# Reordering of the projection stream: the first gate-A tiles move into the V/G block product, and the retention and attention schedule is retimed

A Trainium2 kernel in Tile, reviewed for correctness before it was run.

## The reference

~~~python
import math
import jax, jax.numpy as jnp
from jax import lax
import numpy as np
D_MODEL = 1024
BATCH = 1
SEQ = 512
DEPTH = 2
GRID_W = 64
NA_HEADS = 8
NA_HEAD_DIM = 64
NA_WIN_ROWS = 8
NA_WIN_COLS = 16
NA_W = NA_HEADS * NA_HEAD_DIM
RET_HEADS = 4
RET_QK_DIM = 128
RET_V_DIM = 256
RET_CHUNK = 128
RET_QK_W = RET_HEADS * RET_QK_DIM
RET_V_W = RET_HEADS * RET_V_DIM
ROPE_BASE = 10000.0
IN_SIZES = (NA_W, NA_W, NA_W, RET_QK_W, RET_QK_W, RET_V_W, RET_V_W, D_MODEL, D_MODEL)
IN_SPLITS = tuple(int(s) for s in np.cumsum(IN_SIZES)[:-1])
D_IN = int(sum(IN_SIZES))
D_FF = 2816
CONV_W = 3
PLE_DIM = 256
LN_EPS = 1e-5
GN_EPS = 1e-6
DEEPNORM_ALPHA = (2.0 * DEPTH) ** 0.25
DEEPNORM_BETA = (8.0 * DEPTH) ** -0.25
kernel_name = "hybrid_na2d_retention_deepnorm_encoder"
def layer_norm(x, g, b):
    xf = x.astype(jnp.float32)
    mu = jnp.mean(xf, axis=-1, keepdims=True)
    var = jnp.mean(jnp.square(xf - mu), axis=-1, keepdims=True)
    y = (xf - mu) * lax.rsqrt(var + LN_EPS) * g.astype(jnp.float32) + b.astype(jnp.float32)
    return y.astype(x.dtype)
def rotary(x, pos):
    half = x.shape[-1] // 2
    inv = ROPE_BASE ** (-jnp.arange(half, dtype=jnp.float32) / half)
    ang = pos[:, None] * inv[None, :]
    cos, sin = jnp.cos(ang), jnp.sin(ang)
    x1, x2 = x[..., :half].astype(jnp.float32), x[..., half:].astype(jnp.float32)
    return jnp.concatenate([x1 * cos - x2 * sin, x2 * cos + x1 * sin], axis=-1).astype(x.dtype)
def neighbourhood_attention(q, k, v, rpb):
    B, T, H, dh = q.shape
    rows = T // GRID_W
    wr = min(NA_WIN_ROWS, rows)
    scale = dh ** -0.5
    q_g = q.reshape(B, rows, GRID_W, H, dh).transpose(1, 0, 3, 2, 4)
    k_g = k.reshape(B, rows, GRID_W, H, dh).transpose(0, 3, 1, 2, 4)
    v_g = v.reshape(B, rows, GRID_W, H, dh).transpose(0, 3, 1, 2, 4)
    cols = np.arange(GRID_W)
    col_start = np.clip(cols - NA_WIN_COLS // 2, 0, GRID_W - NA_WIN_COLS)
    col_idx = col_start[:, None] + np.arange(NA_WIN_COLS)[None, :]
    col_off = col_idx - cols[:, None] + (NA_WIN_COLS - 1)
    def row_step(args):
        r, q_row = args
        rs = jnp.clip(r - wr // 2, 0, rows - wr)
        k_rows = lax.dynamic_slice_in_dim(k_g, rs, wr, axis=2)
        v_rows = lax.dynamic_slice_in_dim(v_g, rs, wr, axis=2)
        k_win = jnp.take(k_rows, col_idx, axis=3)
        v_win = jnp.take(v_rows, col_idx, axis=3)
        s = jnp.einsum('bhcd,bhrckd->bhcrk', q_row, k_win).astype(jnp.float32) * scale
        row_off = rs + jnp.arange(wr) - r + (NA_WIN_ROWS - 1)
        bias = jnp.take(rpb[:, row_off], col_off, axis=2)
        s = s + bias.transpose(0, 2, 1, 3)[None].astype(jnp.float32)
        pr = jax.nn.softmax(s.reshape(B, H, GRID_W, wr * NA_WIN_COLS), axis=-1)
        pr = pr.reshape(B, H, GRID_W, wr, NA_WIN_COLS).astype(v.dtype)
        return jnp.einsum('bhcrk,bhrckd->bhcd', pr, v_win)
    out = lax.map(row_step, (jnp.arange(rows), q_g))
    return out.transpose(1, 0, 3, 2, 4).reshape(B, T, H * dh)
def retention_dir(q, k, v, gamma, include_diag):
    B, H, T, dk = q.shape
    dv = v.shape[-1]
    C = RET_CHUNK
    n = T // C
    qc = q.reshape(B, H, n, C, dk)
    kc = k.reshape(B, H, n, C, dk)
    vc = v.reshape(B, H, n, C, dv)
    log_g = jnp.log(gamma)
    i = np.arange(C)
    diff = i[:, None] - i[None, :]
    mask = (diff >= 0) if include_diag else (diff > 0)
    dpos = np.maximum(diff, 0).astype(np.float32)
    decay_in = jnp.where(mask[None], jnp.exp(log_g[:, None, None] * dpos[None]), 0.0)
    s = jnp.einsum('bhnid,bhnjd->bhnij', qc, kc) * decay_in[None, :, None]
    inner = jnp.einsum('bhnij,bhnje->bhnie', s, vc)
    zeta = jnp.exp(log_g[:, None] * (C - 1 - i).astype(np.float32))
    xi = jnp.exp(log_g[:, None] * (i + 1).astype(np.float32))
    chunk_decay = jnp.exp(log_g * C)
    kv = jnp.einsum('bhnjd,bhnje->nbhde', kc * zeta[None, :, None, :, None], vc)
    def body(S, kv_c):
        return S * chunk_decay[None, :, None, None] + kv_c, S
    S0 = jnp.zeros((B, H, dk, dv), kv.dtype)
    _, S_prev = lax.scan(body, S0, kv)
    cross = jnp.einsum('bhnid,nbhde->bhnie', qc, S_prev) * xi[None, :, None, :, None]
    return (inner + cross).reshape(B, H, T, dv)
def bidirectional_retention(q, k, v, g, decay_f, decay_b):
    B, T, H, dk = q.shape
    pos = jnp.arange(T, dtype=jnp.float32)
    qh = rotary(q.transpose(0, 2, 1, 3), pos)
    kh = rotary(k.transpose(0, 2, 1, 3), pos) * (dk ** -0.5)
    vh = v.reshape(B, T, H, RET_V_DIM).transpose(0, 2, 1, 3)
    gam_f = jax.nn.sigmoid(decay_f.astype(jnp.float32))
    gam_b = jax.nn.sigmoid(decay_b.astype(jnp.float32))
    fwd = retention_dir(qh, kh, vh, gam_f, True)
    bwd = jnp.flip(retention_dir(jnp.flip(qh, 2), jnp.flip(kh, 2), jnp.flip(vh, 2), gam_b, False), 2)
    o = (fwd + bwd).astype(jnp.float32)
    mu = jnp.mean(o, axis=-1, keepdims=True)
    var = jnp.mean(jnp.square(o - mu), axis=-1, keepdims=True)
    o = ((o - mu) * lax.rsqrt(var + GN_EPS)).astype(v.dtype)
    o = o.transpose(0, 2, 1, 3).reshape(B, T, H * RET_V_DIM)
    return jax.nn.silu(g) * o
def conv_glu_ffn(x, w_up, conv_w, conv_b, w_down):
    h = x @ w_up
    hp = jnp.pad(h, ((0, 0), (1, 1), (0, 0)))
    h = hp[:, :-2] * conv_w[0] + hp[:, 1:-1] * conv_w[1] + hp[:, 2:] * conv_w[2] + conv_b
    a, b = jnp.split(h, 2, axis=-1)
    return (jax.nn.gelu(a) * b) @ w_down
def setup_inputs(seed: int = 0) -> dict:
    key = jax.random.key(seed)
    ks = jax.random.split(key, 20)
    f32 = jnp.float32
    nrm = lambda k, shape: jax.random.normal(k, shape, f32)
    beta = DEEPNORM_BETA
    col_scale = np.ones((D_IN,), np.float32)
    col_scale[2 * NA_W:3 * NA_W] = beta
    v0 = 3 * NA_W + 2 * RET_QK_W
    col_scale[v0:v0 + RET_V_W] = beta
    gam = 1.0 - 2.0 ** (-5.0 - np.arange(RET_HEADS))
    base_logit = jnp.asarray(np.log(gam / (1.0 - gam)), f32)
    return {
        "x": nrm(ks[0], (BATCH, SEQ, D_MODEL)),
        "p": nrm(ks[1], (DEPTH, BATCH, SEQ, PLE_DIM)),
        "w_in": nrm(ks[2], (DEPTH, D_MODEL, D_IN)) * (D_MODEL ** -0.5) * jnp.asarray(col_scale),
        "na_rpb": 0.02 * nrm(ks[3], (DEPTH, NA_HEADS, 2 * NA_WIN_ROWS - 1, 2 * NA_WIN_COLS - 1)),
        "ret_decay_f": base_logit + 0.01 * nrm(ks[4], (DEPTH, RET_HEADS)),
        "ret_decay_b": base_logit + 0.01 * nrm(ks[5], (DEPTH, RET_HEADS)),
        "w_branch_a": nrm(ks[6], (DEPTH, NA_W, D_MODEL)) * (NA_W ** -0.5) * beta,
        "w_branch_b": nrm(ks[7], (DEPTH, RET_V_W, D_MODEL)) * (RET_V_W ** -0.5) * beta,
        "w_out": nrm(ks[8], (DEPTH, D_MODEL, D_MODEL)) * (D_MODEL ** -0.5) * beta,
        "ln1_g": 1.0 + 0.02 * nrm(ks[9], (DEPTH, D_MODEL)),
        "ln1_b": 0.02 * nrm(ks[10], (DEPTH, D_MODEL)),
        "w_up": nrm(ks[11], (DEPTH, D_MODEL, 2 * D_FF)) * (D_MODEL ** -0.5) * beta,
        "conv_w": nrm(ks[12], (DEPTH, CONV_W, 2 * D_FF)) * (CONV_W ** -0.5),
        "conv_b": 0.02 * nrm(ks[13], (DEPTH, 2 * D_FF)),
        "w_down": nrm(ks[14], (DEPTH, D_FF, D_MODEL)) * (D_FF ** -0.5) * beta,
        "w_ple_gate": nrm(ks[15], (DEPTH, D_MODEL, D_MODEL)) * (D_MODEL ** -0.5),
        "w_ple_proj": nrm(ks[16], (DEPTH, PLE_DIM, D_MODEL)) * (PLE_DIM ** -0.5) * beta,
        "ln2_g": 1.0 + 0.02 * nrm(ks[17], (DEPTH, D_MODEL)),
        "ln2_b": 0.02 * nrm(ks[18], (DEPTH, D_MODEL)),
    }
def reference(x, p, w_in, na_rpb, ret_decay_f, ret_decay_b, w_branch_a, w_branch_b, w_out,
              ln1_g, ln1_b, w_up, conv_w, conv_b, w_down, w_ple_gate, w_ple_proj, ln2_g, ln2_b):
    B, T, _ = x.shape
    for i in range(DEPTH):
        proj = x @ w_in[i]
        q_na, k_na, v_na, q_r, k_r, v_r, g_r, gate_a, gate_b = jnp.split(proj, IN_SPLITS, axis=-1)
        ya = neighbourhood_attention(q_na.reshape(B, T, NA_HEADS, NA_HEAD_DIM),
                                     k_na.reshape(B, T, NA_HEADS, NA_HEAD_DIM),
                                     v_na.reshape(B, T, NA_HEADS, NA_HEAD_DIM), na_rpb[i])
        yb = bidirectional_retention(q_r.reshape(B, T, RET_HEADS, RET_QK_DIM),
                                     k_r.reshape(B, T, RET_HEADS, RET_QK_DIM),
                                     v_r, g_r, ret_decay_f[i], ret_decay_b[i])
        merged = jax.nn.sigmoid(gate_a) * (ya @ w_branch_a[i]) + jax.nn.sigmoid(gate_b) * (yb @ w_branch_b[i])
        y = merged @ w_out[i]
        x = layer_norm(DEEPNORM_ALPHA * x + y, ln1_g[i], ln1_b[i])
        ffn = conv_glu_ffn(x, w_up[i], conv_w[i], conv_b[i], w_down[i])
        ple = jax.nn.sigmoid(x @ w_ple_gate[i]) * (p[i] @ w_ple_proj[i])
        x = layer_norm(DEEPNORM_ALPHA * x + ffn + ple, ln2_g[i], ln2_b[i])
    return x
_drawn_inputs = setup_inputs
def setup_inputs(seed=0):
    import zlib
    import numpy as np
    out = dict(_drawn_inputs(seed))
    spreads = {}
    factors = {'na_rpb': 54.139,
     'ret_decay_f': 22.664,
     'ret_decay_b': 22.888,
     'w_branch_a': 5.787,
     'conv_b': 8.0}
    for name, (base, spread) in spreads.items():
        noise = np.random.default_rng([zlib.crc32(name.encode()), seed]).standard_normal(out[name].shape)
        drawn = base * np.exp(spread * noise) if base else spread * noise
        out[name] = __import__('jax').numpy.asarray(drawn.astype(out[name].dtype))
    for name, factor in factors.items():
        out[name] = (out[name] * factor).astype(out[name].dtype)
    return out
~~~

## The kernel before

This version passed the check below.

Parts that the change does not touch are left out, as marked.

~~~python
import math
import numpy as np
import concourse.bass as bass
import concourse.tile as tile
from concourse import mybir
F32 = mybir.dt.float32
F32R = mybir.dt.float32r
AF = mybir.ActivationFunctionType
ALU = mybir.AluOpType
AX = mybir.AxisListType
P = 128
D = 1024
T = 512
DEPTH = 2
NCH = 148
DFF = 2816
NF = DFF // P
LN_EPS = 1e-5
GN_EPS = 1e-6
ALPHA = (2.0 * DEPTH) ** 0.25
RPB_PAD = 16
RPB_N = 8 * 15 * 31
N_UNIT = 27
N_RAW = 3
N_W = 3
N_TMP = 6
N_WARM = 9
UP0, DN0 = 82, 126
SEGS = (3, 4, 4)
LOOK = 3
HELD = {3: ("a", "c"), 4: ("c",)}
FIRST = {(1, 2), (1, 3)}
XT_HELD = (("t3",), ("t3", "t4"))
DEEP = 5
FILL = ("q1", "k1", "ga0", "ga1", "nq0", "nk0", "q2", "ga2", "k2", "ga3", "nq1", "nk1", "q3", "ga4", "k3", "nq2", "nk2",
        "nq3", "nk3", "vn", "ga5", "ga6", "ga7")
RET_AT = (1, 6, 11, 16)
NA_AT = (18, 21, 23, 25, 28, 31, 33, 35)
ORD = ('vector', 'scalar', 'tensor', 'gpsimd', 'sync')
RESIDENT = {(l, c) for l in range(DEPTH) for c in range(68, 72)}
VG = ("0a", "0c", "1a", "0t1", "1c", "0t2", "1t1", "0d", "1t2", "0t3", "1d", "0t4", "1t3", "q", "1t4")
VG_EARLY = "d"
VG_HELD = (("0t1", "1t1", "0t2"), ("0a", "0c", "0t1", "1t1"))
def _ap(t, off, dims):
    return bass.AP(t.tensor, t.offset + off, [list(t.ap[0])] + [list(d) for d in dims])
class _Ordered:
    on = set()
    def __init__(self, tc, eng, name):
        self.tc, self.eng, self.name = tc, eng, name
    def __getattr__(self, op):
        f = getattr(self.eng, op)
        if self.name not in _Ordered.on:
            return f
        def g(*a, **k):
            r = f(*a, **k)
            self.tc.keep_in_program_order(r)
            return r
        return g
class _Engines:
    def __init__(self, tc):
        for n in ("vector", "scalar", "tensor", "gpsimd", "sync"):
            setattr(self, n, _Ordered(tc, getattr(tc.nc, n), n))
def _f(a):
    return a.bitcast(F32)
def trunk(tc, wpack, x_nat, x_tr, p_tr, rpb, decay, ln_par, ln_col, conv, cos_t, sin_t, dist, xi_d, zd, mask, ident_d, out):
# ... lines 66 to 68 left out
    with ExitStack() as es:
        pool = lambda name, bufs, **k: es.enter_context(tc.tile_pool(name=name, bufs=bufs, **k))
# ... lines 71 to 74 left out
        wp = pool("wsplit", N_W)
        tp = pool("tmp", N_TMP)
        bp = pool("bias", 2)
        sp = pool("small", 8)
# ... lines 79 to 84 left out
        def unit_r(s):
            return up.tile([P, 2, 512], F32R, tag="u", name=nm(s))
        def unit_f(s, shape=(P, 1024)):
            return up.tile(list(shape), F32, tag="u", name=nm(s))
        def tmp(s, n=512):
            return tp.tile([P, n], F32, tag="t", name=nm(s))
        def bank(s):
            return pp.tile([P, 512], F32, tag="b", name=nm(s))
        def small(s, n):
            return sp.tile([P, n], F32, tag=f"s{n}", name=nm(s))
        ident = cp.tile([P, P], F32, name="ident")
        dist_sb = cp.tile([P, 384], F32, name="dist_sb")
        xi_sb = cp.tile([P, 512], F32, name="xi_sb")
        zd_sb = cp.tile([P, 4], F32, name="zd_sb")
        mask_sb = cp.tile([P, 512], F32, name="mask_sb")
        cos_sb = cp.tile([P, 512], F32, name="cos_sb")
        sin_sb = cp.tile([P, 512], F32, name="sin_sb")
        mhalf = cp.tile([P, 8], F32, name="mhalf")
        nc.gpsimd.memset(mhalf, -0.5)
        def split(hi, lo, src, eng=None):
            nc.scalar.copy(hi, src)
            if eng is None:
                nc.vector.tensor_sub(lo, src, _f(hi))
            else:
                eng.tensor_tensor(lo, src, _f(hi), ALU.subtract)
        class Item:
            def __init__(self, kind, src, width, pool=None, plus=None, own=None):
                self.kind, self.src, self.width, self.pool, self.plus, self.own = kind, src, width, pool, plus, own
                self.raw = self.hl = None
                self.nxt = self.early = self.eng = None
        def block_items(pos, held, early):
            out = []
            prev = {}
            for kind, src, plus in (("a", "a", None), ("c", "c", None), ("t1", None, "b"), ("t2", None, "d"),
                                    ("d", "d", None), ("t3", "b", "d"), ("t4", None, "c")):
                for j in range(2):
                    at = lambda q: None if q is None else pos[q, j]
                    it = Item(kind, at(src), pos["a", j][3], plus=at(plus), own=kind in ("a", "t3"), pool=held.get(kind))
                    if kind in ("a", "t1", "t2", "t4"):
                        if j in prev:
                            prev[j].nxt = it
                        prev[j] = it
                    if kind == "t3":
                        [o for o in out if o.kind == early][j].early = it
                    out.append(it)
            return out
        def down_items(l, s):
            cb, n = DN0 + 2 * sum(SEGS[:s]), SEGS[s]
            pos = {}
            if n == 4:
                for i, q in enumerate("acbd"):
                    for j in range(2):
                        pos[q, j] = (l, cb + 2 * i + j, 0, 1024)
            else:
                for i, q in enumerate("acbd"):
                    pos[q, 0] = (l, cb + i, 0, 1024)
                    pos[q, 1] = (l, cb + 4 + i // 2, 512 * (i % 2), 512)
            held = {k: up for k in HELD[n]}
            if s == len(SEGS) - 1:
                held.update({k: xp for k in XT_HELD[l]})
            return block_items(pos, held, "a")
        def vg_items(l):
            by = {}
            for b in range(2):
                pos = {(q, j): (l, 12 * b + 2 * i + j, 0, 1024) for i, q in enumerate("acbd") for j in range(2)}
                for it in block_items(pos, {k[1:]: up for k in VG_HELD[l] if k[0] == str(b)}, VG_EARLY):
                    by.setdefault(f"{b}{it.kind}", []).append(it)
            by["q"] = [Item("w", (l, 8, 0, 1024), 1024)]
            return [it for k in VG for it in by[k]]
        class Stream:
            def __init__(self):
                self.seq = []
                for l in range(DEPTH):
                    tile = 0
                    plain = lambda c: self.seq.append(Item("w", (l, c, 0, 1024), 1024, pool=up if (l, c) in RESIDENT else None))
                    self.seq += vg_items(l)
                    plain(9)
                    for f in FILL:
                        if f[0] in "qk":
                            h = int(f[1])
                            plain(12 * (h // 2) + 8 + 2 * (h % 2) + "qk".index(f[0]))
                        elif f[:2] == "ga":
                            plain(52 + int(f[2]))
                        elif f == "vn":
                            for c in range(32, 36):
                                plain(c)
                        else:
                            plain(24 + 2 * int(f[2]) + "qk".index(f[1]))
                    for c in (*range(36, 52), *range(60, UP0)):
                        plain(c)
                    for s, n in enumerate(SEGS):
                        for c in range(UP0 + 2 * tile, UP0 + 2 * (tile + 2 * n)):
                            plain(c)
                        tile += 2 * n
                        self.seq += down_items(l, s)
                for it in self.seq:
                    if it.src is not None and it.src[:2] in FIRST:
                        it.eng = nc.gpsimd
                self.nload = self.nprep = self.nget = 0
                self.xw = None
            def add(self, it):
                l, c, o, w = it.plus
                nc.gpsimd.dma_start(it.raw[:, :w], wpack[l, c][:, o:o + w], accum_op=ALU.add)
            def fetch(self, it, part=None):
                l, c, o, w = it.src
                if it.raw is None:
                    if it.own:
                        it.raw = up.tile([P, 1024], F32, tag="u", name=nm("raw" + it.kind))
                    else:
                        it.raw = rp.tile([P, 1024], F32, tag="raw", name=nm("raw"))
                cs = slice(0, w) if part is None else slice(part * 512, (part + 1) * 512)
                nc.sync.dma_start(it.raw[:, cs], wpack[l, c][:, o + cs.start:o + cs.stop])
                if it.plus is not None:
                    self.add(it)
            def load(self, n, part=None):
                while self.nload < min(n, len(self.seq)):
                    it = self.seq[self.nload]
                    if it.src is not None and it.kind != "t3":
                        self.fetch(it, part)
                        if it.early is not None:
                            self.fetch(it.early)
                    self.nload += part != 0
                    if part == 0:
                        return
            def prep(self, n, part=None):
                while self.nprep < min(n, len(self.seq)):
                    if part is None:
                        self.load(self.nprep + 1)
                    it = self.seq[self.nprep]
                    if it.hl is None:
                        if it.pool is xp:
                            if self.xw is None:
                                self.xw = [xp.tile([P, 8, 2, 512], F32R, tag="xt", name=nm("xw")), 0]
                            it.hl = tuple(self.xw[0][:, self.xw[1] + i].rearrange("p a b -> p (a b)") for i in range(2))
                            self.xw[1] += 2
                        else:
                            pl, th, tl = (up, "u", "u") if it.pool is not None else (wp, "hi", "lo")
                            it.hl = (pl.tile([P, 1024], F32R, tag=th, name=nm("hi")), pl.tile([P, 1024], F32R, tag=tl, name=nm("lo")))
                    hi, lo = it.hl
                    cs = slice(0, it.width) if part is None else slice(part * 512, (part + 1) * 512)
                    split(hi[:, cs], lo[:, cs], it.raw[:, cs], it.eng)
                    if part == 0:
                        return
                    if it.nxt is not None:
                        it.nxt.raw = it.raw
                        self.add(it.nxt)
                    it.raw = None
                    self.nprep += 1
            def get(self, ahead=None):
                if ahead is None:
                    n, room = self.nget + 1, N_W - (self.seq[self.nget].pool is None)
                    while n < min(len(self.seq), self.nget + 1 + DEEP):
                        it = self.seq[n]
                        if it.pool is None:
                            if room == 0:
                                break
                            room -= 1
                        elif it.kind == "w":
                            break
                        n += 1
                    self.prep(n)
                else:
                    self.prep(self.nget + 1 + ahead)
                self.load(self.nprep + LOOK)
                it = self.seq[self.nget]
                w, it.hl = it.hl, None
                self.nget += 1
                return w
        ws = Stream()
        def mm3(ps, lh, ll, rh, rl, start, stop, more=False):
            nc.tensor.matmul(ps, lh, rh, start=start, stop=False, skip_group_check=more)
            nc.tensor.matmul(ps, lh, rl, start=False, stop=False, skip_group_check=more)
            nc.tensor.matmul(ps, ll, rh, start=False, stop=stop, skip_group_check=more)
        def gemm_t(xs, nk=8, wt=None, off=0):
            hi, lo = ws.get() if wt is None else wt
            ps = bank("gt")
            for k in range(nk):
                c = slice(off + k * P, off + (k + 1) * P)
                xh, xl = xs(k)
                mm3(ps, hi[:, c], lo[:, c], xh, xl, k == 0, k == nk - 1)
            return ps
        def gn_part(ps, lh, w, c, t, nchunk):
# ... lines 267 to 271 left out
        def gemm_n(lh, nchunk, pss, upto=None, post=None, ahead=lambda c: None):
            pss += [bank("gn") for _ in range(4)]
            for c in range(nchunk if upto is None else upto):
                w = ws.get(ahead(c))
                for t in range(4):
                    gn_part(pss[t], lh, w, c, t, nchunk)
                    if post is not None and c == nchunk - 1:
                        post(t, pss[t])
                yield
# ... lines 281 to 318 left out
        def proj_ln(lh, nchunk, z, add, g, b, done, follow):
            st = [sp.tile([P, 2, 6], F32, tag="bn", name=nm("bn")) for _ in range(4)]
# ... lines 321 to 334 left out
        warm = tp.tile([P, 512], mybir.dt.bfloat16, tag="t", name="warm")
# ... lines 336 to 339 left out
        xt = xp.tile([P, 8, 2, 512], F32R, tag="xt", name="xt_0")
# ... lines 341 to 358 left out
        def second_half():
# ... lines 360 to 368 left out
            nc.sync.dma_start(sin_sb, sin_t)
            nc.sync.dma_start(xi_sb, xi_d.to_broadcast([P, 512]))
            nc.sync.dma_start(zd_sb, zd)
            nc.sync.dma_start(dist_sb, dist)
            nc.sync.dma_start(ident, ident_d)
            nc.sync.dma_start(mask_sb, mask)
            decay_logs()
            yield
        NDL = DEPTH * 8
        lgs = cp.tile([P, NDL], F32, name="lgs")
        nlg = cp.tile([P, NDL], F32, name="nlg")
        zeta = cp.tile([P, DEPTH * 4, 4], F32, name="zeta")
        def decay_logs():
            dl, e, den, s2, acc = (cp.tile([P, NDL], F32, name=f"dl_{i}") for i in range(5))
            nc.sync.dma_start(dl, decay.to_broadcast([P, NDL]))
            nc.vector.tensor_scalar_mul(e, dl, -1.0)
            nc.vector.tensor_tensor(e, e, dl, ALU.min)
# ... lines 386 to 404 left out
        scr = dp.tile([T, D], F32, name="x_scr")
        gscr = dp.tile([8, P, 512], F32, name="g_scr")
        pending = None
        for l in range(DEPTH):
            xs = lambda k: (xt[:, k, 0, :], xt[:, k, 1, :])
            lhx = lambda k, s, t: xt[:, k, s, t * P:(t + 1) * P]
            Vh, Vl, G, qr, kr, qx, kf, wx = ({} for _ in range(8))
            ybt = {}
            def v_tile(hp, t, src):
                if (hp, t // 2) not in Vh:
                    Vh[hp, t // 2] = unit_r("vh")
                    Vl[hp, t // 2] = unit_r("vl")
                split(Vh[hp, t // 2][:, t % 2, :], Vl[hp, t // 2][:, t % 2, :], src)
            def g_tile(hp, t, ng):
                if (hp, t // 2) not in G:
                    G[hp, t // 2] = unit_f("g", (P, 2, 512))
                nc.scalar.activation(G[hp, t // 2][:, t % 2, :], ng, AF.Silu, scale=-1.0)
            def vg_sums(xf):
                S = {k: (up.tile([P, 4, 256], F32R, tag="u", name=nm("sh")), up.tile([P, 4, 256], F32R, tag="u", name=nm("sl")))
                     for k in ("t1", "t2", "t3", "d")}
                op = dict(op0=ALU.mult, op1=ALU.subtract)
                v = lambda t: t.rearrange("p (k c) -> p k c", k=2)
# ... lines 427 to 430 left out
                for kp in range(2):
                    f["t1", kp] = tmp("s1")
                    nc.vector.tensor_sub(v(f["t1", kp]), xf[1, kp][:, :, 1, :], xf[1, kp][:, :, 0, :])
                    part("t1", kp)
                yield S
                for kp in range(2):
                    f["t2", kp] = tmp("s2")
                    nc.vector.scalar_tensor_tensor(v(f["t2", kp]), v(f.pop(("t1", kp))), -1.0, xf[0, kp][:, :, 0, :], **op)
                    part("t2", kp)
                yield
                for kp in range(2):
                    f["d", kp] = tmp("s4")
                    nc.vector.scalar_tensor_tensor(v(f["d", kp]), v(f.pop(("t2", kp))), -1.0, xf[0, kp][:, :, 1, :], **op)
                    part("d", kp)
                for kp in range(2):
                    f["t3", kp] = tmp("s3")
                    nc.vector.tensor_sub(v(f["t3", kp]), xf[0, kp][:, :, 0, :], xf[1, kp][:, :, 0, :])
                    part("t3", kp)
                yield
            def vg(steps):
                u, v, keep = {}, {}, {}
                two = lambda name: [bank(name) for _ in range(2)]
                S = None
                def product(kind, ps, first):
                    lh = {"a": lambda k, s, i: xt[:, k, s, i * P:(i + 1) * P],
                          "c": lambda k, s, i: xt[:, 4 + k, s, i * P:(i + 1) * P],
                          "t4": lambda k, s, i: xt[:, 4 + k, s, 256 + i * P:256 + (i + 1) * P]}.get(kind)
                    if lh is None:
                        lh = lambda k, s, i: S[kind][s][:, k, i * P:(i + 1) * P]
                    for j in range(2):
                        hi, lo = ws.get()
                        for i in range(2):
                            for kk in range(2):
                                k, r = 2 * j + kk, slice(kk * 512, (kk + 1) * 512)
                                mm3(ps[i], lh(k, 0, i), lh(k, 1, i), hi[:, r], lo[:, r], first and k == 0, k == 3, not first)
                def copies(ps, name):
                    out = [tmp(name) for _ in range(2)]
                    for i in range(2):
                        nc.scalar.copy(out[i], ps[i])
                    return out
                for key in VG:
                    for g in steps.get(key, ()):
                        r = next(g, None)
                        S = r if isinstance(r, dict) else S
                    if key == "q":
                        q_head(0)
                        continue
                    hp, kind = int(key[0]), key[1:]
                    if kind == "a":
                        u[hp] = two("u")
                        product(kind, u[hp], True)
                        keep[hp, "p1"] = copies(u[hp], "p1")
                    elif kind == "c":
                        w = two("w")
                        product(kind, w, True)
                        p1 = keep.pop((hp, "p1"))
                        for i, t in enumerate(p1):
                            nc.vector.tensor_add(t, t, w[i])
                        for i, t in enumerate(p1):
                            v_tile(hp, i, t)
                    elif kind == "t1":
                        v[hp] = two("v")
                        product(kind, v[hp], True)
                        p5 = unit_f("p5", (P, 2, 512))
                        keep[hp, "p5"] = [p5[:, i] for i in range(2)]
                        for i in range(2):
                            nc.scalar.copy(p5[:, i], v[hp][i])
                    elif kind == "t2":
                        product(kind, u[hp], False)
                        keep[hp, "u2"] = copies(u[hp], "u2")
                    elif kind == "d":
                        product(kind, v[hp], False)
                        for i, t in enumerate(keep.pop((hp, "u2"))):
                            nc.vector.tensor_add(t, t, v[hp][i])
                            g_tile(hp, i, t)
                    elif kind == "t3":
                        product(kind, u[hp], False)
                        for i, t in enumerate(keep.pop((hp, "p5"))):
                            nc.vector.tensor_add(t, t, u[hp][i])
                            g_tile(hp, 2 + i, t)
                    else:
                        product(kind, u[hp], False)
                        for i in range(2):
                            v_tile(hp, 2 + i, u[hp][i])
            def rotated(t1, ps, sc):
                t2 = tmp("t2")
                if sc is None:
                    nc.vector.tensor_mul(t1, ps, cos_sb)
                    nc.vector.tensor_mul(t2[64:128], ps[0:64], sin_sb[0:64])
                    nc.vector.tensor_mul(t2[0:64], ps[64:128], sin_sb[64:128])
                else:
                    op = dict(op0=ALU.mult, op1=ALU.mult)
                    nc.vector.scalar_tensor_tensor(t1, ps, sc, cos_sb, **op)
                    nc.vector.scalar_tensor_tensor(t2[64:128], ps[0:64], sc, sin_sb[0:64], **op)
                    nc.vector.scalar_tensor_tensor(t2[0:64], ps[64:128], sc, sin_sb[64:128], **op)
                nc.vector.tensor_add(t1, t1, t2)
                u = unit_r("qk")
                split(u[:, 0, :], u[:, 1, :], t1)
                return u
            def decays(h):
                w = unit_f("wx", (P, 2, 512))
                lf, lb = 8 * l + h, 8 * l + 4 + h
                W = w[:, 0, :384]
                nc.vector.tensor_scalar_mul(W, dist_sb, nlg[:, lb:lb + 1])
                nc.vector.scalar_tensor_tensor(W, dist_sb, lgs[:, lf:lf + 1], W, op0=ALU.mult, op1=ALU.min)
                nc.scalar.activation(W, W, AF.Exp)
                nc.scalar.activation(w[:, 1, 0:256], xi_sb[:, 0:256], AF.Exp, scale=lgs[:, lb:lb + 1])
                nc.scalar.activation(w[:, 1, 256:512], xi_sb[:, 256:512], AF.Exp, scale=lgs[:, lf:lf + 1])
                return w
            kfs = {}
            def q_head(h):
                wx[h] = decays(h)
                t1 = tmp("t1")
                qr[h] = rotated(t1, gemm_t(xs), None)
                nc.vector.tensor_mul(t1, t1, wx[h][:, 1, :])
                u = qx[h] = unit_r("qx")
                split(u[:, 0, :], u[:, 1, :], t1)
            def k_head(h):
                if h % 2 == 0:
                    kfs[h // 2] = unit_f("kf", (P, 2, 512))
                kf[h] = kfs[h // 2][:, h % 2, :]
                kr[h] = rotated(kf[h], gemm_t(xs), P ** -0.5)
            def ret_head(h):
                q, k, k1, W = qr.pop(h), kr.pop(h), kf.pop(h), wx.pop(h)[:, 0, :]
                A = []
                for c in range(2):
                    ps = bank("s")
                    n = slice(c * 256, (c + 1) * 256)
                    for i in range(2):
                        m = slice((2 * c + 1 - i) * P, (2 * c + 2 - i) * P)
                        mm3(ps[:, i * 256:(i + 1) * 256], k[:, 0, m], k[:, 1, m], q[:, 0, n], q[:, 1, n], True, True)
                    ta = tmp("ta")
                    nc.vector.tensor_mul(ta.rearrange("p (i n) -> p i n", i=2), ps.rearrange("p (i n) -> p i n", i=2),
                                         _ap(W, 0, [[128, 2], [1, 256]]))
# ... lines 565 to 568 left out
                for j in range(4):
                    nc.tensor.transpose(ps[:, j * P:(j + 1) * P], k1[:, j * P:(j + 1) * P], ident)
                kz = unit_r("kz")
                for j in range(4):
# ... lines 573 to 590 left out
                for tq in range(2):
# ... lines 592 to 602 left out
                    st = sp.tile([P, 2, 6], F32, tag="bn", name=nm("gn"))
                    mv = sp.tile([P, 2, 2], F32, tag="gmv", name=nm("gmv"))
# ... lines 605 to 621 left out
                yield
            qn, kn, kl, vn = {}, {}, {}, {}
            HALVES = ((slice(0, 64), slice(64, 128)), (slice(64, 128), slice(0, 64)))
            xc = {}
            def column_tiles(k):
                for kk in (k, k + 1):
                    xc[kk] = unit_r("xc")
                    for i in range(2):
                        nc.scalar.copy(xc[kk][:, i, :].rearrange("p (t r c) -> p r t c", t=4, c=16),
                                       xt[:, kk, i, :].rearrange("p (r t c) -> p r t c", t=4, c=16))
            def na_q(m):
                ps = gemm_t(xs)
                qs = tmp("qs")
                nc.scalar.activation(_ap(qs, 0, [[16, 8], [128, 3], [1, 16]]), _ap(ps, 8, [[64, 8], [16, 3], [1, 16]]),
                                     AF.Copy, scale=0.125)
# ... lines 637 to 639 left out
                for i, (a, b) in enumerate(HALVES):
                    nc.scalar.copy(u[a, i, :], qs[a])
                    nc.vector.tensor_sub(u[b, i, :], qs[a], _f(u[a, i, :]))
            def na_k(m):
                ps = gemm_t(xs)
                u = kn[m] = unit_r("kn")
                w = kl[m] = unit_r("kl")
# ... lines 647 to 651 left out
            def na_v():
                def lhc(k, s, t):
                    if k % 2 == 0 and k < 6 and k + 2 not in xc:
                        column_tiles(k + 2)
                    return xc[k][:, s, t * P:(t + 1) * P]
                def vn_tile(t, ps):
                    u = vn[t] = up.tile([P, 8, 2, 64], F32R, tag="u", name=nm("vn"))
# ... lines 659 to 661 left out
            def na_head(h):
                m, rr = h // 2, (h % 2) * 64
                tb = bp.tile([P, 249], F32, tag="tb", name=nm("tb"))
                nc.sync.dma_start(tb, rpb[l, h])
                B = bp.tile([P, 512], F32, tag="B", name=nm("B"))
                for o, off, st in ((0, 0, 16), (256, 8, 0)):
                    v3 = lambda x: x[:, o:o + 256].rearrange("p (b r j) -> p b r j", b=2, j=16)
                    nc.vector.tensor_add(v3(B), _ap(tb, off, [[st, 2], [31, 8], [1, 16]]), v3(mask_sb))
                S = unit_f("S")
                q, k, kw = qn[m], kn[m], kl[m]
                hs = slice(rr, rr + 64)
                def kv(a, g):
                    return _ap(a, 16 * g if g < 3 else 0, [[16 if g < 3 else 48, 2], [64, 8], [1, 16]])
                for b in range(2):
                    ps = bank("ns")
# ... lines 677 to 682 left out
                    if b == 0:
                        nc.vector.tensor_add(S[:, 0:512].rearrange("p (g n) -> p g n", g=2), ps.rearrange("p (g n) -> p g n", g=2),
                                             _ap(B, 0, [[0, 2], [1, 256]]))
                    else:
                        nc.vector.tensor_add(S[:, 512:1024], ps, B)
                nmx = small("nmx", 4)
# ... lines 689 to 711 left out
                ov = {0: _ap(po, 0, [[384, 2], [1, P]]), 1: po[:, 0:256], 2: po[:, 128:384], 3: po[:, 256:512]}
                for i, kt in enumerate((1, 3, 2, 0)):
                    c = slice((kt % 2) * 256, (kt % 2) * 256 + 256)
                    lv = vn[kt][:, h, :, :].rearrange("p s f -> p (s f)")
                    for sp_ in range(2):
                        nc.tensor.matmul(ov[kt], lv, pt[kt // 2][:, sp_, c], start=i == 0 and sp_ == 0, stop=i == 3 and sp_ == 1)
                if h % 2 == 0:
                    ya[m] = tmp("ya")
                yl = tmp("yl")
                nc.scalar.copy(yl[0:64], po[64:128])
                nc.vector.tensor_add(ya[m][hs], po[0:64], yl[0:64])
                if h % 2:
                    u = yat[m] = unit_r("yat")
                    for o, dims, so, sdims in ((8, [[64, 8], [16, 3], [1, 16]], 0, [[16, 8], [128, 3], [1, 16]]),
                                               (0, [[64, 8], [56, 2], [1, 8]], 384, [[16, 8], [8, 2], [1, 8]])):
                        split(_ap(u[:, 0, :], o, dims), _ap(u[:, 1, :], o, dims), _ap(ya[m], so, sdims))
                yield
            sab = {}
            def gate_a(m):
                sg = tmp("sga")
                nc.scalar.activation(sg, gemm_t(xs), AF.Sigmoid)
                nc.sync.dma_start(gscr[m], sg)
            def gates():
                for m in range(8):
                    sab[m] = unit_f("sab", (P, 2, 512))
                    nc.scalar.activation(sab[m][:, 1, :], gemm_t(xs), AF.Sigmoid)
                    yield
                    bb = gemm_t(lambda k: (ybt[k][:, 0, :], ybt[k][:, 1, :]))
                    nc.vector.tensor_mul(sab[m][:, 1, :], bb, sab[m][:, 1, :])
                    yield
            sums = vg_sums(xf)
            if l == 0:
                rest = second_half()
                vg({"0a": [rest], "0c": [rest], "1a": [sums], "0t1": [sums, rest], "1c": [sums]})
            else:
                vg({"0c": [pending[0](2, xt, xf)], "1a": [sums], "0t1": [sums], "1c": [sums]})
                _Ordered.on = set()
            k_head(0)
            plan = {}
            def at(slot, g):
                plan.setdefault(slot, []).append(g)
            for h, s0 in enumerate(RET_AT):
                g = ret_head(h)
                for i in (0, 2, 3, 5):
                    at(s0 + i, g)
            for h in range(8):
                g = na_head(h)
                for i, s0 in enumerate((20, 22, 25)):
                    at(s0 - 20 + NA_AT[h], g)
            def fillers():
                for i, f in enumerate(FILL):
                    if f == "vn":
                        yield from na_v()
                        continue
                    if FILL[i + 1:i + 2] == ("vn",):
                        column_tiles(0)
                    {"q": q_head, "k": k_head, "nq": na_q, "nk": na_k, "ga": gate_a}[f[:-1]](int(f[-1]))
                    yield
                yield from gates()
            fl = fillers()
            slot = 0
            while True:
                for g in plan.pop(slot, []):
                    next(g)
                slot += 1
                if next(fl, 0) == 0:
                    break
            assert not plan, plan
            xsrc = x_nat if l == 0 else scr
            xn = []
            for t in range(4):
                z = unit_f("xn")
                nc.sync.dma_start(z, xsrc[t * P:(t + 1) * P, :])
                xn.append(z)
            if l:
# ... lines 787 to 791 left out
            for m in range(8):
                if m % 2 == 0:
                    wa = ws.get()
                ba = gemm_t(lambda k: (yat[k][:, 0, :], yat[k][:, 1, :]), nk=4, wt=wa, off=(m % 2) * 512)
                sa, sb = sab[m][:, 0, :], sab[m][:, 1, :]
                if m % 4 == 0:
                    for i in range(m, m + 4):
                        nc.sync.dma_start(sab[i][:, 0, :], gscr[i])
                nc.vector.tensor_mul(sa, ba, sa)
                nc.vector.tensor_add(sa, sa, sb)
# ... lines 802 to 805 left out
            pst = unit_f("pst")
            nc.sync.dma_start(pst, p_tr[l])
            ptr = [unit_r("ptr") for _ in range(2)]
            for k in range(2):
                split(ptr[k][:, 0, :], ptr[k][:, 1, :], pst[:, k * 512:(k + 1) * 512])
            xt = xp.tile([P, 8, 2, 512], F32R, tag="xt", name=nm("x1t"))
# ... lines 812 to 815 left out
            R = [unit_f("R") for _ in range(4)]
# ... lines 817 to 820 left out
            for cb in range(2):
                c = slice(cb * 512, (cb + 1) * 512)
                def ple_tile(t, ps):
                    sg = tmp("psg")
                    nc.scalar.activation(sg, ps, AF.Sigmoid)
                    nc.vector.tensor_mul(R[t][:, c], R[t][:, c], sg)
                    nc.vector.scalar_tensor_tensor(R[t][:, c], xn[t][:, c], ALPHA, R[t][:, c], op0=ALU.mult, op1=ALU.add)
                drain(gemm_n(lhx, 4, [], post=ple_tile))
            cw = bp.tile([P, 2 * NF, 4], F32, tag="cw", name=nm("cw"))
            nc.sync.dma_start(cw, conv[l])
            last = l == DEPTH - 1
            _Ordered.on = set(ORD)
            def up_tile(i):
                half = []
                for ab in range(2):
                    ps = gemm_t(xs)
                    ci = ab * NF + i
                    a = tmp("ca")
                    nc.scalar.activation(a, ps, AF.Identity, bias=cw[:, ci, 3:4], scale=cw[:, ci, 1:2])
                    nc.vector.scalar_tensor_tensor(a[:, 1:], ps[:, :-1], cw[:, ci, 0:1], a[:, 1:], op0=ALU.mult, op1=ALU.add)
# ... lines 841 to 848 left out
            st = [sp.tile([P, 2, 6], F32, tag="bn", name=nm("bn")) for _ in range(4)]
            for s, n in enumerate(SEGS):
                a11, k2, sa, sb, sums = {}, {}, {}, {}, []
                def s_parts(p, g1, g2):
                    ta, tb = tmp("ta"), tmp("tb")
                    op = dict(op0=ALU.mult, op1=ALU.subtract)
                    nc.vector.tensor_sub(ta[:, H1], g2[:, H2], g1[:, H2])
# ... lines 856 to 861 left out
                for p in range(n):
                    g1 = up_tile(tile)
                    if p % 2 == 0:
                        a11p = up.tile([P, 2, 2, 256], F32R, tag="u", name=nm("a11"))
# ... lines 866 to 868 left out
                    tile += 2
                    k2[p] = unit_r("k2")
                    split(k2[p][:, 0, :], k2[p][:, 1, :], g2)
                    sums.append((p, g1, g2))
                    if p < n - 1:
# ... lines 874 to 913 left out
                if fin and not last:
                    gb = cp.tile([P, 2, 8], F32, name="gb")
# ... lines 916 to 999 left out
                if not last:
                    ws.xw = None
                    xt = xp.tile([P, 8, 2, 512], F32R, tag="xt", name=nm("xt"))
# ... lines 1003 to 1021 left out
def _stat(w):
    K, N = w.shape
    return w.reshape(K // P, P, N // P, P).transpose(2, 1, 0, 3).reshape(N // P, P, K)
def _mov(w):
    K, N = w.shape
# ... lines 1027 to 1073 left out
def _consts():
# ... lines 1075 to 1089 left out
    mk = lambda v: np.tile(np.where(v, 0.0, -1e30).astype(f).reshape(P, 2, 1, 16), (1, 1, 8, 1)).reshape(P, 256)
    mask = np.concatenate([mk(vi), mk(ve)], 1)
    return cos_t, sin_t, dist, xi, zd, mask, np.eye(P, dtype=f)
def kernel(x, p, w_in, na_rpb, ret_decay_f, ret_decay_b, w_branch_a, w_branch_b, w_out,
# ... lines 1094 to 1096 left out
    A = lambda v: np.asarray(v)
# ... lines 1098 to 1118 left out
    args = [nc.dram_tensor(f"in_{k}", v.shape, F32, kind="ExternalInput").ap() for k, v in arr.items()]
    o = nc.dram_tensor("out_0", (T, D), F32, kind="ExternalOutput").ap()
# ... lines 1121 to 1125 left out
~~~

## The change

The change spreads three of the eight gate-A projections (`ga0` to `ga2`) through the V/G block-product sequence, so that the tensor engine has independent work between the Strassen-style steps. `k0` moves into the filler list, and one helper, `plain_items`, now produces the weight items for both lists so that the stream order follows the compute order. `RET_AT` and `NA_AT` are tightened to the shorter filler list, so every retention and neighbourhood attention head but the first retention head starts at a lower slot number. No arithmetic is meant to change.

~~~diff
--- before.py
+++ after.py
@@ -31,15 +31,15 @@
 HELD = {3: ("a", "c"), 4: ("c",)}
 FIRST = {(1, 2), (1, 3)}
 XT_HELD = (("t3",), ("t3", "t4"))
 DEEP = 5
-FILL = ("q1", "k1", "ga0", "ga1", "nq0", "nk0", "q2", "ga2", "k2", "ga3", "nq1", "nk1", "q3", "ga4", "k3", "nq2", "nk2",
-        "nq3", "nk3", "vn", "ga5", "ga6", "ga7")
-RET_AT = (1, 6, 11, 16)
-NA_AT = (18, 21, 23, 25, 28, 31, 33, 35)
+FILL = ("k0", "q1", "k1", "nq0", "nk0", "q2", "ga3", "k2", "ga4", "nq1", "nk1", "q3", "ga5", "k3", "nq2", "nk2",
+        "nq3", "nk3", "vn", "ga6", "ga7")
+RET_AT = (1,5,9,14)
+NA_AT = (17, 20, 22, 24, 26, 28, 31, 33)
 ORD = ('vector', 'scalar', 'tensor', 'gpsimd', 'sync')
 RESIDENT = {(l, c) for l in range(DEPTH) for c in range(68, 72)}
-VG = ("0a", "0c", "1a", "0t1", "1c", "0t2", "1t1", "0d", "1t2", "0t3", "1d", "0t4", "1t3", "q", "1t4")
+VG = ("0a", "0c", "1a", "0t1", "ga0", "1c", "0t2", "1t1", "ga1", "0d", "1t2", "0t3", "ga2", "1d", "0t4", "1t3", "q0", "1t4")
 VG_EARLY = "d"
 VG_HELD = (("0t1", "1t1", "0t2"), ("0a", "0c", "0t1", "1t1"))
 def _ap(t, off, dims):
     return bass.AP(t.tensor, t.offset + off, [list(t.ap[0])] + [list(d) for d in dims])
@@ -148,29 +148,29 @@
             for b in range(2):
                 pos = {(q, j): (l, 12 * b + 2 * i + j, 0, 1024) for i, q in enumerate("acbd") for j in range(2)}
                 for it in block_items(pos, {k[1:]: up for k in VG_HELD[l] if k[0] == str(b)}, VG_EARLY):
                     by.setdefault(f"{b}{it.kind}", []).append(it)
-            by["q"] = [Item("w", (l, 8, 0, 1024), 1024)]
-            return [it for k in VG for it in by[k]]
+            return [it for k in VG for it in (by[k] if k in by else plain_items(l, k))]
+        def plain_items(l, f):
+            if f[0] in "qk":
+                h = int(f[1])
+                cs = [12 * (h // 2) + 8 + 2 * (h % 2) + "qk".index(f[0])]
+            elif f[:2] == "ga":
+                cs = [52 + int(f[2])]
+            elif f == "vn":
+                cs = range(32, 36)
+            else:
+                cs = [24 + 2 * int(f[2]) + "qk".index(f[1])]
+            return [Item("w", (l, c, 0, 1024), 1024) for c in cs]
         class Stream:
             def __init__(self):
                 self.seq = []
                 for l in range(DEPTH):
                     tile = 0
                     plain = lambda c: self.seq.append(Item("w", (l, c, 0, 1024), 1024, pool=up if (l, c) in RESIDENT else None))
                     self.seq += vg_items(l)
-                    plain(9)
                     for f in FILL:
-                        if f[0] in "qk":
-                            h = int(f[1])
-                            plain(12 * (h // 2) + 8 + 2 * (h % 2) + "qk".index(f[0]))
-                        elif f[:2] == "ga":
-                            plain(52 + int(f[2]))
-                        elif f == "vn":
-                            for c in range(32, 36):
-                                plain(c)
-                        else:
-                            plain(24 + 2 * int(f[2]) + "qk".index(f[1]))
+                        self.seq += plain_items(l, f)
                     for c in (*range(36, 52), *range(60, UP0)):
                         plain(c)
                     for s, n in enumerate(SEGS):
                         for c in range(UP0 + 2 * tile, UP0 + 2 * (tile + 2 * n)):
@@ -471,10 +471,10 @@
                 for key in VG:
                     for g in steps.get(key, ()):
                         r = next(g, None)
                         S = r if isinstance(r, dict) else S
-                    if key == "q":
-                        q_head(0)
+                    if key[0] not in "01":
+                        fill[key[:-1]](int(key[-1]))
                         continue
                     hp, kind = int(key[0]), key[1:]
                     if kind == "a":
                         u[hp] = two("u")
@@ -537,8 +537,12 @@
                 nc.scalar.activation(w[:, 1, 0:256], xi_sb[:, 0:256], AF.Exp, scale=lgs[:, lb:lb + 1])
                 nc.scalar.activation(w[:, 1, 256:512], xi_sb[:, 256:512], AF.Exp, scale=lgs[:, lf:lf + 1])
                 return w
             kfs = {}
+            def gate_a(m):
+                sg = tmp("sga")
+                nc.scalar.activation(sg, gemm_t(xs), AF.Sigmoid)
+                nc.sync.dma_start(gscr[m], sg)
             def q_head(h):
                 wx[h] = decays(h)
                 t1 = tmp("t1")
                 qr[h] = rotated(t1, gemm_t(xs), None)
@@ -726,28 +730,24 @@
                                                (0, [[64, 8], [56, 2], [1, 8]], 384, [[16, 8], [8, 2], [1, 8]])):
                         split(_ap(u[:, 0, :], o, dims), _ap(u[:, 1, :], o, dims), _ap(ya[m], so, sdims))
                 yield
             sab = {}
-            def gate_a(m):
-                sg = tmp("sga")
-                nc.scalar.activation(sg, gemm_t(xs), AF.Sigmoid)
-                nc.sync.dma_start(gscr[m], sg)
             def gates():
                 for m in range(8):
                     sab[m] = unit_f("sab", (P, 2, 512))
                     nc.scalar.activation(sab[m][:, 1, :], gemm_t(xs), AF.Sigmoid)
                     yield
                     bb = gemm_t(lambda k: (ybt[k][:, 0, :], ybt[k][:, 1, :]))
                     nc.vector.tensor_mul(sab[m][:, 1, :], bb, sab[m][:, 1, :])
                     yield
+            fill = {"q": q_head, "k": k_head, "nq": na_q, "nk": na_k, "ga": gate_a}
             sums = vg_sums(xf)
             if l == 0:
                 rest = second_half()
                 vg({"0a": [rest], "0c": [rest], "1a": [sums], "0t1": [sums, rest], "1c": [sums]})
             else:
                 vg({"0c": [pending[0](2, xt, xf)], "1a": [sums], "0t1": [sums], "1c": [sums]})
                 _Ordered.on = set()
-            k_head(0)
             plan = {}
             def at(slot, g):
                 plan.setdefault(slot, []).append(g)
             for h, s0 in enumerate(RET_AT):
@@ -764,9 +764,9 @@
                         yield from na_v()
                         continue
                     if FILL[i + 1:i + 2] == ("vn",):
                         column_tiles(0)
-                    {"q": q_head, "k": k_head, "nq": na_q, "nk": na_k, "ga": gate_a}[f[:-1]](int(f[-1]))
+                    fill[f[:-1]](int(f[-1]))
                     yield
                 yield from gates()
             fl = fillers()
             slot = 0
~~~

## The check

The check is the build for the chip, then a run in the instruction-level simulator with its race detector on. The run must end, and the outputs must be finite and agree with the reference within bounds. The ways it can end:

A. it passes
B. a data race: two accesses to the same memory (SBUF, PSUM or DRAM) that nothing orders, a PSUM bank conflict among them
C. a semaphore race: a wait that different increments can meet, or an increment or clear that is not ordered with a wait and can change what the wait sees
D. deadlock or hang: instructions wait on each other for ever, whether the build finds the cycle, the simulator stops, or the run times out
E. NaN or inf turns up in an output or on the way
F. wrong values: finite, but they differ from the reference by more than the check allows
G. a read of memory that was never written or still holds another tile's data, or an access out of bounds
H. the build refuses the kernel: no space, an operand or instruction that the hardware rules do not allow, or a check of the builder such as low-precision accumulation
I. the chip stops the program with an error

## The review, before the run

**Weight stream against use.** `vg_items` walks the same `VG` that `vg()` walks, and both `FILL` loops walk one list. `plain_items` gives `q0` chunk 8 and `k0` chunk 9, as before. `ga0..ga2` in `VG` plus `ga3..ga7` in `FILL` make eight gates, each loaded once. `key[0] not in "01"` separates the two key kinds, and `fill` is bound before `vg` is called. Safe.

**Slot plan.** `k0` is filler 0, and `ret_head(0)` starts at slot 1. Heads 1, 2 and 3 start at 5, 9 and 14, after `k1` (index 2), `k2` (7) and `k3` (13). `vn` takes indices 18 to 21, and the first third stage of `na_head` is at 17+5=22, just after it. With four `vn` yields there are 40 filler yields, and the last planned slot is 33+5=38, so `assert not plan` holds. The `gates()` product that reads `ybt` starts at index 25, after `ret_head(3)` ends at slot 19. Safe.

**Reads of `xt`.** `gate_a` reads all 512 tokens. In layer 0 the three `rest` steps are all issued by `0t1`, before `ga0`. In layer 1 `pending[0]` runs at `0c`. `gscr` is a tracked DRAM tile. Safe as far as shown.

**Temporaries (6).** At `ga0` the two `p1` and two `s2` tiles are live, and `sga` is a fifth. At `1c`, `s4` and `s3` reuse slots that free without later work. At `ga1` there are two `u2` tiles plus `sga`. Safe.

**PSUM banks.** Every accumulator is a full bank from `bank()`, and the Trainium skill's PSUM page gives eight 2 KiB banks per partition. Lifetimes in `vg`:
- `u[0]`: 2 banks, from `0a` to `0t4`.
- `u[1]`: 2 banks, from `1a` to `1t4`.
- `v[0]`: 2 banks, from `0t1` to the `tensor_add` in `0d`.
- `v[1]`: 2 banks, from `1t1` to `1d`.
- `w`: 2 banks, inside `0c` and `1c` only.

At `ga0`, `u[0]`, `u[1]` and `v[0]` hold 6 banks, so its bank is the seventh. The second `w` bank of `1c` then waits only for the sigmoid of `ga0`, which is earlier work. At `ga2`, `v[0]` is gone, so 6+1 fits. At `q0` there is ample room.

At `ga1` the order is `"1t1", "ga1", "0d"`. After `1t1` the live banks are `u[0]`, `u[1]`, `v[0]` and `v[1]`, which is 8 of 8. `gemm_t` then asks for a ninth with `ps = bank("gt")`. The first bank that can free is one of `v[0]`, and it needs the matmuls of `0d` and the `nc.vector.tensor_add(t, t, v[hp][i])` that follows them. Both come after `ga1` in the code.

In layer 0 nothing shown pins the engine order. The scheduler may run `0d` ahead of `ga1`: `0d` needs no new bank, and its two weight tiles fit beside the `ga1` weight in `N_W = 3`. That layer can get through.

In layer 1 it cannot. `_Ordered.on = set(ORD)` is set in the feed-forward part of layer 0, and the visible reset comes only after layer 1's `vg(...)` call. `ORD` contains `'tensor'`, so each matmul goes through `keep_in_program_order`. The first matmul of `ga1` waits for a bank, the bank waits for `0d`, and the matmuls of `0d` must follow those of `ga1` on the same engine. That is a cycle, found when slots are assigned during the build.

The old sequence peaked at exactly 8 (`1c` with `w`, then `1t1`) and had no bank request while all eight were held. Its `q` came after both `v` pairs and `u[0]` had been drained.

**Numerics.** Products and their inner order are unchanged.

Least trusted place: `"1t1", "ga1", "0d"` in `VG`, in layer 1. The remaining doubt is whether the omitted lines relax the ordering before that `vg`.

A 0.10, B 0.01, C 0.01, D 0.83, E 0.01, F 0.01, G 0.01, H 0.02, I 0.00

Forecast: D

## The result

The version deadlocked.

~~~text
DeadlockException: Deadlock detected!
Tile B_1609_9436 (needed by I-9437, InstTensorTensor from kernel.py::673) is waiting for a slot of tag 'B' of pool 'bias' (bufs=2); all of that tag's slots are held by B_1544_9110, B_1582_9297.
Tile tb_1654_9680 (needed by I-9681, InstDMACopy from kernel.py::669) is waiting for a slot of tag 'tb' of pool 'bias' (bufs=2); all of that tag's slots are held by tb_1608_9434, tb_1630_9550.
Tile gt_1275_7494 (needed by I-7495, InstMatmult from kernel.py::55) is waiting for a slot of tag 'b' of pool 'psum' (bufs=8); all of that tag's slots are held by u_1192_7096, u_1193_7097, u_1227_7239, u_1228_7240, v_1235_7281, v_1236_7282, v_1269_7460, v_1270_7461.
If the tiles on a line above must be live at the same time, raise bufs= for their tag or give some of them another tag.
  line 1121, in kernel: with tile.TileContext(nc) as tc:
~~~

## The repair

A later version passed the same check. Against the failing version:

~~~diff
--- before.py
+++ after.py
@@ -26,25 +26,25 @@
 N_TMP = 6
 N_WARM = 9
 UP0, DN0 = 82, 126
 SEGS = (3, 4, 4)
 LOOK = 3
 HELD = {3: ("a", "c"), 4: ("c",)}
 FIRST = {(1, 2), (1, 3)}
 XT_HELD = (("t3",), ("t3", "t4"))
 DEEP = 5
-FILL = ("k0", "q1", "k1", "nq0", "nk0", "q2", "ga3", "k2", "ga4", "nq1", "nk1", "q3", "ga5", "k3", "nq2", "nk2",
+FILL = ("k0", "q1", "k1", "nq0", "nk0", "q2", "k2", "ga4", "nq1", "nk1", "q3", "ga5", "k3", "nq2", "nk2",
         "nq3", "nk3", "vn", "ga6", "ga7")
 RET_AT = (1,5,9,14)
 NA_AT = (17, 20, 22, 24, 26, 28, 31, 33)
 ORD = ('vector', 'scalar', 'tensor', 'gpsimd', 'sync')
 RESIDENT = {(l, c) for l in range(DEPTH) for c in range(68, 72)}
-VG = ("0a", "0c", "1a", "0t1", "ga0", "1c", "0t2", "1t1", "ga1", "0d", "1t2", "0t3", "ga2", "1d", "0t4", "1t3", "q0", "1t4")
+VG = ("0a", "0c", "1a", "0t1", "1c", "ga0", "0t2", "ga1", "0d", "0t3", "1t1", "0t4", "ga2", "1t2", "ga3", "1d", "1t3", "q0", "1t4")
 VG_EARLY = "d"
 VG_HELD = (("0t1", "1t1", "0t2"), ("0a", "0c", "0t1", "1t1"))
 def _ap(t, off, dims):
     return bass.AP(t.tensor, t.offset + off, [list(t.ap[0])] + [list(d) for d in dims])
 class _Ordered:
     on = set()
     def __init__(self, tc, eng, name):
         self.tc, self.eng, self.name = tc, eng, name
     def __getattr__(self, op):
~~~

## Which parts matter

Each of these was run through the same check:

- only the part of the repair at lines 35 to 35 (from `FILL = ("k0", "q1", "k1", "nq0", "nk0", "q2", "ga3", "k2", "ga4", "nq1`) of the failing version: deadlocked, as before
- only the part of the repair at lines 41 to 41 (from `VG = ("0a", "0c", "1a", "0t1", "ga0", "1c", "0t2", "1t1", "ga1", "0d",`) of the failing version: passed the check

## Why

**The fault.** The lines that cause it are the new `VG` sequence `"1t1", "ga1", "0d"`, together with `_Ordered.on = set(ORD)`. Every `bank()` tile has tag `b` in pool `psum`, which has 8 slots. In code order the eight holders named in the message are taken as follows:

- `0a`: two `u` banks (`u_1192`, `u_1193`).
- `1a`: two `u` banks (`u_1227`, `u_1228`).
- `0t1`: two `v` banks (`v_1235`, `v_1236`).
- `1t1`: two `v` banks (`v_1269`, `v_1270`).

The name counter rises in this same order. `ga1` comes next: `gemm_t` runs `ps = bank("gt")`, a ninth bank, which is `gt_1275`. So the waiter stands after all its holders in the code. The last reads of those holders stand after the waiter:

- `v[0]` is last read in `0d` (`nc.vector.tensor_add(t, t, v[hp][i])`).
- `u[0]` is last read in `0t4`.
- `v[1]` is last read in `1d`.
- `u[1]` is last read in `1t4`.

The earliest release needs the matmuls of `0d`.

Running `0d` ahead of `ga1` would break the tie, but ordering forbids it. The message puts the waiting matmul at `kernel.py::55`. `VG` is line 41 of the failing version, and 14 lines below it is `r = f(*a, **k)` inside `_Ordered`. The matmul was therefore issued through `keep_in_program_order`. In the printed code the ordering is switched on in the feed-forward part and emptied only after layer 1's `vg(...)`, so this is layer 1. The matmuls of `ga1` wait for a bank, the bank waits for `0d`, and the matmuls of `0d` must follow `ga1` on the tensor engine.

**The other two lines of the message.** The `B` and `tb` tiles belong to `na_head`, which runs later in the code and outside the ordered region. Heads already holding slots presumably cannot finish because their scores need PSUM and the tensor engine. This is an inference. Both tags are of pool `bias`, which keeps `bufs=2` in the run of the `VG` line alone, which passed, so its size is not the cause.

**The repair.** The `VG` line alone passed; the `FILL` line alone deadlocked as before. The new order moves `1t1` after `0d` and `0t3`, so in code order the last read of `v[0]` comes before the first write of `v[1]`. The counts become:

- `1c`: `u[0]`, `u[1]`, `v[0]` and `w` hold 8. `w` is then freed by adds that depend only on earlier matmuls.
- `ga0` and `ga1`: 6 held plus 1.
- `1t1`: `u[0]`, `u[1]` and `v[1]` hold 6.
- `ga2`: placed after `0t4`, at most 6 held plus 1.
- `ga3`: placed after `1t2`, with `u[1]` and `v[1]` held, 4 plus 1.

No bank is requested while all eight wait on later matmuls. This cures the cycle; it does not merely silence the check.

**The `FILL` edit.** It drops `"ga3"`, which the new `VG` now contains. It has no part in the deadlock. With the `VG` line alone, gate 3 is computed twice into `gscr[3]`, and the check still passes. With the `FILL` line alone, neither list would compute gate 3; the deadlock came first.

**Not settled.** Moving only `"ga1"` to after `"0d"` leaves 6 held plus 1, so by the bank count it should suffice (not run). Layer 0 has the same order, and the message indicates that it got through: all nine bank tiles it names are of layer 1, and tiles of one tag get their slots in code order, so layer 0's banks had been given out and released.

## On a chip

The build stops, so no program reaches a chip, and nothing shown ran there. The conflict is real rather than a checker's scruple: the Trainium skill's PSUM page gives eight banks per partition and matmuls that start and complete in program order, and all eight banks hold data still needed by later steps. From that and the code, such a program in this order would either wait for ever or overwrite a live accumulator.

## The review in hindsight

The review named the cause and the letter. The deciding step was counting live banks key by key and finding "which is 8 of 8" at `ga1`. It then checked that the first release, `0d`, "must follow those of `ga1` on the same engine" because the ordering is still on in layer 1.

The count alone would not have settled it, since a free scheduler could have run `0d` first. Finding where `_Ordered.on` is set and reset turned pressure into a cycle.

Its stated doubt, whether omitted lines relax the ordering before that `vg`, is closed by `kernel.py::55`, the wrapper's own line. Its statement that layer 0 "can get through" agrees with the message, in which every bank holder and the bank waiter belong to layer 1.

The closed suspicions about `plain_items` and the slot plan agree with the `VG`-only run, which kept all the rest of the change and passed. The count of temporaries was made for the failing `VG` order, which that run did not use; the message names no tile of tag `t`.

## What to carry to other kernels

When independent work is slipped into a sequence that holds long-lived accumulators, count the live PSUM banks at the insertion point, including the bank the inserted work needs. If the count exceeds the slots, find the instruction that frees the first one and check whether it, or anything it waits for, comes after the waiting instruction on an engine held to program order. Here the same kind of insertion passed in the repaired order, where at most six banks were held, and was fatal in the ordered layer where all eight were held.
